# A change to a kernel

A Trainium2 kernel in Tile. Each change is traced through the code before it is run; then its result is given, and at the end why.

## The inputs

From the reference program:

~~~python
D_MODEL = 1024
BATCH = 1
SEQ = 1024
DEPTH = 1
D_MIX = D_MODEL
D_POOL = D_MIX // 2
POOL_WINDOWS = (2, 4, 8, 16)
N_POOL_GROUPS = len(POOL_WINDOWS)
POOL_GROUP = D_POOL // N_POOL_GROUPS
HEAD_DIM = 64
D_ATTN = D_MIX - D_POOL
N_HEADS = D_ATTN // HEAD_DIM
N_KV_HEADS = 2
GQA_GROUP = N_HEADS // N_KV_HEADS
D_KV = N_KV_HEADS * HEAD_DIM
WINDOW = 128
BLOCK = 128
IN_WIDTHS = (D_POOL, D_POOL, D_ATTN, D_KV, D_KV, D_ATTN)
D_IN = sum(IN_WIDTHS)
EPS = 1e-6
NEG_INF = -1e30
CHUNK = 64
Q_BLOCK = 128
H_FOX = 8
H_CHK = 8
W_FOX = H_FOX * HEAD_DIM
W_CHK = H_CHK * HEAD_DIM
LEFT_CHUNKS = 8
MAX_REL = 128
N_REL = 2 * MAX_REL + 1
N_BRANCH = 2
D_FF = 4 * D_MODEL
NEG = -1e30
N_IN = 3 * W_FOX + H_FOX + 3 * W_CHK + N_BRANCH * D_MODEL
SPLITS = tuple(np.cumsum([W_FOX, W_FOX, W_FOX, H_FOX, W_CHK, W_CHK, W_CHK]).tolist())
_drawn_inputs = setup_inputs
def setup_inputs(seed=0):
    out = dict(first_inputs(seed))
    for name, value in second_inputs(seed + 1).items():
        if name != "x":
            out[name + "_2"] = value
    return out
def setup_inputs(seed=0):
    import zlib
    import numpy as np
    out = dict(_drawn_inputs(seed))
    spreads = {}
    factors = {'attn_sinks': 5.432,
     'norm1_2': 8.0,
     'rel_bias_2': 3.264,
     'norm2_2': 3.597,
     'final_norm_2': 2.673}
    for name, (base, spread) in spreads.items():
        noise = np.random.default_rng([zlib.crc32(name.encode()), seed]).standard_normal(out[name].shape)
        drawn = base * np.exp(spread * noise) if base else spread * noise
        out[name] = __import__('jax').numpy.asarray(drawn.astype(out[name].dtype))
    for name, factor in factors.items():
        out[name] = (out[name] * factor).astype(out[name].dtype)
    return out
~~~

## The kernel

This version passes the check below. Parts that the changes do not touch are left out, as marked.

~~~python
import heapq
import math
from collections import deque
from contextlib import ExitStack
import concourse.bass as bass
import concourse.tile as tile
from concourse import mybir
from concourse.masks import make_identity
from concourse._compat import with_exitstack
F32 = mybir.dt.float32
F32R = mybir.dt.float32r
I32 = mybir.dt.int32
# ... lines 13 to 16 left out
D = 1024
# ... lines 18 to 22 left out
class Emit:
    def __init__(self, ctx, tc, a):
        self.tc, self.nc, self.a = tc, tc.nc, a
        pool = lambda n, b, **kw: ctx.enter_context(tc.tile_pool(name=n, bufs=b, **kw))
        self.cp = pool("const", 1)
        self.up = pool("half", NU)
        self.sp = pool("row", 6)
        self.st = pool("stat", 12)
        self.mmp = pool("mm", 2, space=PSUM)
        self.ssp = pool("ss", 1, space=PSUM)
        self.tp = pool("tp", 2, space=PSUM)
        self.op = pool("oo", 2, space=PSUM)
        self.t = 0.0
        self.seq = 0
        self.heap = []
        self.pending = {}
        self.streams = []
        self.dense, self.wide, self.turn = False, False, 0
    def at(self, dt, fn, tag=None):
        self.seq += 1
        heapq.heappush(self.heap, (self.t + dt, self.seq, fn, tag))
        if tag is not None:
            self.pending[tag] = (self.t + dt, self.seq)
    def _pop(self):
        _, q, fn, tag = heapq.heappop(self.heap)
# ... lines 48 to 50 left out
    def need(self, tag):
        while tag in self.pending:
            self._pop()
    def flush(self):
        while self.heap:
            self._pop()
# ... lines 57 to 62 left out
    def u(self, dt=F32, name="u"):
        return self.up.tile([128, 512], dt, name=name, tag="u")
    def row(self, name="r"):
        return self.sp.tile([128, 1040], F32, name=name, tag="r")
    def stat(self, n=4, name="st"):
        return self.st.tile([128, 8], F32, name=name, tag="st")
    def mmt(self):
        self.turn += 1
        if self.wide:
            pool, tag = ((self.mmp, "mm"), (self.op, "O"), (self.tp, "T"))[self.turn % 3]
            return pool.tile([128, 512], F32, name="mm" + tag, tag=tag)
        if self.dense and self.turn % 2:
            return self.op.tile([128, 512], F32, name="mmo", tag="O")
        return self.mmp.tile([128, 512], F32, name="mm", tag="mm")
    def mm(self, out, lhsT, rhs, start, stop, skip=False):
        self.nc.tensor.matmul(out=out, lhsT=lhsT, rhs=rhs, start=start, stop=stop, skip_group_check=skip)
        n = rhs.shape[-1]
        self.pe(max(106.0, n / 2.4 + 3))
# ... lines 81 to 83 left out
    def hi(self, out, in_):
        self.nc.scalar.copy(out, in_)
    def lo(self, out, in0, hi, eng=None):
        (eng or self.nc.vector).tensor_tensor(out=out, in0=in0, in1=hi.bitcast(F32), op=ALU.subtract)
    def rstd(self, ss, n=1):
# ... lines 89 to 93 left out
class Weights:
    def __init__(self, e):
        self.e, self.specs, self.raw, self.parts = e, [], {}, {}
        self.index, self.n_dma, self.n_split = {}, 0, 0
        self.ahead_split, self.ahead_dma = 1, 3
        self.boost = {}
        self.goal, self.next, self.gap = -1, 0.0, 2300.0
        e.streams.append(self)
    def add(self, name, halves):
        self.index[name] = len(self.specs)
        self.specs.append((name, halves))
# ... lines 105 to 107 left out
        tiles = []
        for src, k in self.specs[i][1]:
# ... lines 110 to 112 left out
        self.raw[i] = tiles
# ... lines 114 to 126 left out
    def want(self, i_split, i_dma, goal=-1):
        n = len(self.specs)
        while self.n_dma <= min(max(i_dma, i_split, goal), n - 1):
            self._dma()
        self.goal = max(self.goal, min(goal, n - 1))
        while self.n_split <= min(i_split, n - 1):
            self._split()
    def get(self, name, ahead=None, half=0):
        i = self.index[name]
        a = self.boost.get(half and (name, half) or name, self.ahead_split) if ahead is None else ahead
        self.want(i, i + max(a, self.ahead_dma), i + a)
        return self.parts[name]
    def pop(self, name):
        return self.parts.pop(name)
class Stream:
    def __init__(self, e, gap):
        self.e, self.steps, self.pos, self.goal, self.next, self.gap = e, [], 0, 0, 0.0, gap
        self.mark = {}
        e.streams.append(self)
    def add(self, fn, key=None):
        self.steps.append(fn)
        if key is not None:
            self.mark[key] = len(self.steps)
    def _one(self):
        fn, self.steps[self.pos] = self.steps[self.pos], None
        self.pos += 1
        fn()
    def tick(self):
        if self.pos < min(self.goal, len(self.steps)) and self.e.t >= self.next:
            self._one()
            self.next = self.e.t + self.gap
    def need(self, key, ahead):
        i = self.mark[key]
        while self.pos < i:
            self._one()
        self.goal = max(self.goal, i + ahead)
class Filler:
    def __init__(self, items):
        self.items = deque(items)
        self.left = sum(i[1] for i in items)
        self.done = set()
        self.cur = None
    def step(self):
        while True:
            if self.cur is None:
                if not self.items:
                    return None
                key, _, fn, *ready = self.items[0]
                if ready and not ready[0]():
                    return None
                self.items.popleft()
                self.cur = (key, fn())
            try:
                d = next(self.cur[1])
                self.left -= d
                return d
            except StopIteration:
                self.done.add(self.cur[0])
                self.cur = None
# ... lines 186 to 199 left out
def run(gen):
    for _ in gen:
        pass
class Group:
    def __init__(self, e, kind, h, G, needs=()):
        self.e, self.kind, self.h, self.G, self.needs = e, kind, h, G, needs
        self.qs = list(range(4 * G, 4 * G + 4))
# ... lines 207 to 212 left out
        if kind == "swa":
            banks = [(0, 2), (1, 3)] if G == 0 else [(4, 6), (3, 5, 7)]
        elif G == 0:
            banks = [(0,), (1, 3), (2,)]
        elif kind == "fox":
            banks = [(0,), (1,), (2,), (3,), (4,), (5, 7), (6,)]
        else:
            banks = [(3,), (4,), (2, 0), (5, 7), (1, 6)]
        self.banks = []
        for bank in banks:
# ... lines 223 to 228 left out
        self.tiles = [self.qs[0:2], self.qs[2:4]] if pair else [[i] for i in self.qs]
        self.pair = pair
        self.sb = {}
        self.ready = {}
        self.nb, self.na = len(self.banks), len(self.tiles)
@with_exitstack
def block_kernel(ctx: ExitStack, tc: tile.TileContext, a: dict):
    e = Emit(ctx, tc, a)
    nc = e.nc
    W = Weights(e)
    ctx.enter_context(tc.manual_schedule())
    V, ACT, POOL, SY = nc.vector, nc.scalar, nc.gpsimd, nc.sync
# ... lines 241 to 247 left out
    def rowhalf(w, kt, ch):
        return (w[kt * 128:(kt + 1) * 128, ch * 512:(ch + 1) * 512].unsqueeze(1), 1)
    W.add("k", colunit(w_in, 1536))
    W.add("v", colunit(w_in, 1664))
    W.add("q0", colunit(w_in, 1024))
    for c, n in FILL1:
        if c not in "oh":
            nm, c0 = {"a": ("ag", 1792), "q": ("q", 1024), "u": ("u", 0), "g": ("pg", 512)}[c]
            W.add(nm + n, colunit(w_in, c0 + 128 * int(n)))
    for ch in range(2):
        for j in range(4):
            W.add(f"wo{ch}{j}", [rowhalf(a["w_out"][0], kt, ch) for kt in (2 * j, 2 * j + 1)])
    W.add("va0", colunit(w_in2, 1024, 256))
    W.add("ka0", colunit(w_in2, 512))
    W.add("qa0", colunit(w_in2, 0))
    fill2 = []
    for p in range(8):
# ... lines 265 to 269 left out
        if p == 1:
            fill2.append(("va1", 1024 + 256, "v"))
        if p == 3:
            fill2.insert(len(fill2) - 2, ("vc0", 1544 + 1024, "v"))
        if p == 5:
            fill2.append(("vc1", 1544 + 1024 + 256, "v"))
        for j in range(2):
            fill2.append((f"g{2 * p + j}", 3080 + 128 * (2 * p + j), "g"))
    for name, c, kind in fill2:
        W.add(name, colunit(w_in2, c, 256 if kind == "v" else 128))
# ... lines 280 to 288 stand in the diff
        eng.dma_start(out=r[:, 0:D], in_=x_d[t * 128:(t + 1) * 128, :])
        return r
    gains = cp.tile([128, 3, 8], F32, name="gains")
    def load_gain(i, n):
        SY.dma_start(out=gains[:, i], in_=a[n][0].rearrange("(k p) -> p k", p=128))
    xr = {t: load_x(t, SY) for t in range(2)}
    W.want(-1, 0)
    load_gain(0, "norm_pre")
    xr.update({t: load_x(t, SY) for t in range(2, 4)})
    W.want(-1, 1)
    xr.update({t: load_x(t, SY) for t in range(4, 6)})
    W.want(-1, 2)
# ... lines 301 to 311 left out
    POOL.memset(e.mhalf, -0.5)
    def load_consts():
        load_gain(1, "norm1_2")
        load_gain(2, "norm2_2")
        SY.dma_start(out=sinks, in_=a["attn_sinks"].to_broadcast([128, 8]))
        SY.dma_start(out=dist, in_=a["c_dist"])
        SY.dma_start(out=ratio, in_=a["c_ratio"])
        SY.dma_start(out=pscale, in_=a["pool_scale"][0].rearrange("(k p) -> p k", p=128))
        SY.dma_start(out=fb[:, 0:8], in_=a["forget_bias_2"].to_broadcast([128, 8]))
# ... lines 321 to 324 left out
        POOL.affine_select(out=tri, in_=ones, pattern=[[1, 128]], compare_op=ALU.is_ge, fill=0.0, base=0, channel_multiplier=-1)
        V.tensor_scalar(out=pscale, in0=pscale, scalar1=0.5, scalar2=None, op0=ALU.mult)
        V.tensor_scalar(out=nsinks, in0=sinks, scalar1=-1.0, scalar2=None, op0=ALU.mult)
    def sumsq(src, acc):
        j = e.ssp.tile([128, 1024], F32, name="junk", tag="S")
        n = src.shape[-1]
        ACT.activation(j[:, 0:n], src, AF.Square, accum_out=acc)
# ... lines 332 to 334 left out
            ps = e.tp.tile([128, 512], F32, name="tp", tag="T")
# ... lines 336 to 341 left out
            def f(ps=ps, h=h, l=l, g=g):
                V.scalar_tensor_tensor(out=l, in0=ps, scalar=g, in1=h.bitcast(F32), op0=ALU.mult, op1=ALU.subtract)
# ... lines 344 to 346 left out
        for half in range(2):
            for k in range(KT):
                del hT[key, half, k]
    def g_T(name, half, key, evac, pop=False, ahead=None):
        parts = W.get(name, ahead, half)
        ps = e.mmt()
        for k in range(KT):
            wh, wl = parts[k // 4]
# ... lines 355 to 366 left out
        yield from g_T(name, 1, key, evac, pop=True)
# ... lines 368 to 375 left out
    def split(src, key=None, dt=0.0, store=None, eng=None):
        h, l = e.u(F32R, "sh"), e.u(F32R, "sl")
        e.at(dt, lambda: e.hi(h, src))
        e.at(dt + 600, lambda: e.lo(l, src, h, eng), key)
        return h, l
# ... lines 381 to 391 left out
                def f(q=q, r=r, hi_r=hi_r, lo_r=lo_r, sc=scales[j]):
                    V.scalar_tensor_tensor(out=q[lo_r], in0=ps[r], scalar=sc, in1=q[hi_r].bitcast(F32),
                                           op0=ALU.mult, op1=ALU.subtract)
# ... lines 395 to 419 left out
            def f(kh=kh, kl=kl, r=r, j=j):
                ACT.copy(kh[64:128], ps[r])
                V.tensor_tensor(out=kl[0:64], in0=ps[r], in1=kh[0:64].bitcast(F32), op=ALU.subtract)
# ... lines 423 to 428 left out
    def v_finish1(half):
        ps = e.tp.tile([128, 512], F32, name="tp", tag="T")
# ... lines 431 to 433 left out
        for j in range(2):
            v = e.u(F32R, "v")
            vv = v.rearrange("p (a d) -> p a d", d=128)
            src = ps[:, j * 256:(j + 1) * 256].rearrange("p (a d) -> p a d", d=64)
            ACT.copy(vv[:, :, 0:64], src)
            def f(vv=vv, src=src):
                V.tensor_tensor(out=vv[:, :, 64:128], in0=src, in1=vv[:, :, 0:64].bitcast(F32), op=ALU.subtract)
# ... lines 441 to 445 left out
    def g_V(kind, g, t, last):
        name = f"v{kind[0] if kind == 'chk' else 'a'}{g}"
        parts = W.get(name)
        half, c = t // 4, slice((t % 4) * 128, (t % 4) * 128 + 128)
        ps = e.mmt()
        for k in range(KT):
            wh, wl = parts[k // 2]
# ... lines 453 to 463 left out
        src = ps[:, 0:256].rearrange("p (a d) -> p a d", d=64)
        ACT.copy(vv[:, :, 0:64], src)
        def f():
            V.tensor_tensor(out=vv[:, :, 64:128], in0=src, in1=vv[:, :, 0:64].bitcast(F32), op=ALU.subtract)
# ... lines 468 to 473 left out
    cb, cT = {}, [None]
# ... lines 475 to 483 left out
        POOL.affine_select(out=d[:, w - 128:w], in_=d[:, w - 128:w], pattern=[[-1, 128]], compare_op=ALU.is_ge,
                           fill=NEG, base=0, channel_multiplier=1)
# ... lines 486 to 488 left out
    def att_A(g, n):
        ps = e.ssp.tile([128, 1024], F32, name="S", tag="S")
        todo = [att_S(g, i, ps, 512 * (i % 2) if g.pair else 0) for i in g.tiles[n]]
        t = 100
        for w, f1, f2, f3, i in todo:
# ... lines 494 to 496 left out
            t3 = t + w * 0.83 + 400
# ... lines 498 to 500 left out
    def att_S(g, i, ps, off):
# ... lines 502 to 514 left out
        for half in range(2):
            lo, hi = max(k0, 512 * half), min(k1, 512 * half + 512)
# ... lines 517 to 523 left out
        src = ps[:, k0 + off:k1 + off]
# ... lines 525 to 552 left out
        def f3():
# ... lines 554 to 568 left out
        for kb, qs, o in entries:
# ... lines 570 to 580 left out
        ps = e.tp.tile([128, 512], F32, name="tp", tag="T")
        entries, w = g.banks[n]
        for kb, qs, o in entries:
# ... lines 584 to 597 left out
    def o_done(g):
# ... lines 599 to 602 left out
        dst = OT[kind, p, G]
        tmp = e.u(name="otmp")
        O = g.O
# ... lines 606 to 615 left out
    def steps(groups):
        prev = None
        for g in list(groups) + [None]:
# ... lines 619 to 622 left out
            while ia < na or ib < nb:
                if ib >= nb or (ia < na and ia * nb <= ib * na * 1.25):
                    order.append(("A", ia))
                    ia += 1
                else:
                    order.append(("B", ib))
                    ib += 1
            for w, n in order:
                if w == "A":
                    yield (g.needs if n == 0 else ()), est["S"]
                    att_A(g, n)
                else:
                    t = max([prev.ready[i] for _, qs, _ in prev.banks[n][0] for i in qs] + [est["T"][0]])
                    if n == 2:
                        t = max(t, est["O"][0])
                    yield (), t
                    att_B(prev, n)
            prev = g
        while pts:
            yield (), e.t + 1500
            att_PV()
    def weave(groups, filler, keep):
        n = sum(g.na + g.nb for g in groups) + 2
        for needs, t in steps(groups):
            t0 = e.t
            filler.ensure(needs)
# ... lines 649 to 654 stand in the diff
            sumsq(xt, ss[:, j:j + 1])
        else:
            jn = e.up.tile([128, 1024], mybir.dt.bfloat16, name="junk", tag="u")
            V.scalar_tensor_tensor(out=jn, in0=xt, scalar=1.0, in1=xt, op0=ALU.mult, op1=ALU.mult,
                                   accum_out=ss[:, j:j + 1])
    def prep_scale(r, j, t, eng):
        xt = xr[t][:, 0:D]
        if eng is ACT:
            ACT.activation(xt, xt, AF.Copy, scale=r[:, j:j + 1])
        else:
            V.tensor_scalar(out=xt, in0=xt, scalar1=r[:, j:j + 1], scalar2=None, op0=ALU.mult)
    def transpose_quarter(half, qd, xs, gi, key):
        c = slice(256 * qd, 256 * qd + 256)
        bank = {}
        def some(kk, js):
            if kk not in bank:
                bank[kk] = (e.tp if kk % 2 else e.op).tile([128, 512], F32, name="tq", tag="T" if kk % 2 else "O")
            for k2 in range(2):
                for j in js:
                    k = 2 * kk + k2
                    e.tr(bank[kk][:, 256 * k2 + 128 * j:256 * k2 + 128 * j + 128],
# ... lines 676 to 678 left out
        yield 872.0
        for kk in range(4):
            some(kk, (1,))
            ps = bank[kk]
            for k2 in range(2):
# ... lines 684 to 688 left out
                src = ps[:, 256 * k2:256 * k2 + 256]
                ACT.activation(h[:, c], src, AF.Copy, scale=g)
                def f(h=h, l=l, g=g, src=src):
                    V.scalar_tensor_tensor(out=l[:, c], in0=src, scalar=g, in1=h[:, c].bitcast(F32),
                                           op0=ALU.mult, op1=ALU.subtract)
                e.at(300, f, (key, half, k) if qd else (key, half, k, 0))
            yield 436.0
    def g_Tq(name, half, qd, key, ps):
        parts = W.get(name)
        c2 = slice(256 * qd, 256 * qd + 256)
        for k in range(KT):
            wh, wl = parts[k // 4]
# ... lines 701 to 707 left out
    def interleave(main, side, start, every):
        side, n = side(), 0
        for _ in main:
            t = start()
            if side is not None and t is not None and e.t >= t:
                n += 1
                if n % every == 0:
                    try:
                        next(side)
                    except StopIteration:
                        side = None
        if side is not None:
            run(side)
# ... lines 721 to 738 left out
    for _ in range(2):
        next(kq)
    prep_scale(r2, 0, 2, V)
    for _ in range(3):
# ... lines 743 to 751 left out
    for _ in range(4):
# ... lines 753 to 760 left out
    for _ in range(2):
# ... lines 762 to 775 left out
        SY.dma_start(out=r.rearrange("p (g f) -> p g f", g=4), in_=a["pool_w"][0].rearrange("g p f -> p g f"))
# ... lines 777 to 791 left out
    def pool_sums(g):
        src = ut.pop(g)
# ... lines 794 to 800 left out
        V.tensor_tensor(out=cur[:, 16:32], in0=cur[:, 16:32], in1=ratio[:, 16 * g:16 * g + 16], op=ALU.mult)
        V.scalar_tensor_tensor(out=cur[:, 16:1040], in0=cur[:, 16:1040], scalar=1.0 / w, in1=src[:, 16:1040],
                               op0=ALU.mult, op1=ALU.subtract)
        for half in range(2):
# ... lines 805 to 808 left out
        for half in halves:
# ... lines 810 to 812 left out
            ps = e.tp.tile([128, 512], F32, name="tp", tag="T")
# ... lines 814 to 820 left out
            def f(ps=ps, sg=sg, y=y):
                V.scalar_tensor_tensor(out=y, in0=ps, scalar=pscale[:, g:g + 1], in1=sg, op0=ALU.mult, op1=ALU.mult)
# ... lines 823 to 845 left out
    items = [fill1[c](int(n)) for c, n in FILL1]
# ... lines 847 to 852 left out
    def n_group(ps, lhs, half, t, wparts, kts, ch=None):
        c = slice((t % 4) * 128, (t % 4) * 128 + 128)
        n = len(kts)
        for i, k in enumerate(kts):
            h, l = lhs[k, half]
            wh, wl = wparts[k]
            e.mm(ps, h[:, c], wh, i == 0, False)
            e.mm(ps, h[:, c], wl, False, False)
            e.mm(ps, l[:, c], wh, False, i == n - 1)
            yield 650.0
    gpost = [e.u(name="gp") for _ in range(2)]
    for j in range(2):
        SY.dma_start(out=gpost[j], in_=a["norm_post"][:, 512 * j:512 * j + 512].to_broadcast([128, 512]))
    y0, ssy = {}, {}
    wo_order = [4, 5, 6, 0, 1, 2, 7, 3]
    def out1(ch, ts):
        if ch not in wo:
            wo.clear()
            wp = wo[ch] = {}
            for j in range(4):
                parts = W.get(f"wo{ch}{j}", 3 - j)
                wp[2 * j], wp[2 * j + 1] = parts
                W.pop(f"wo{ch}{j}")
        wp = wo[ch]
        base = W.index[f"wo{ch}3"]
# ... lines 878 to 896 left out
    def out1_evac(ch, t, ps):
# ... lines 898 to 901 left out
        ss = ssy[t]
# ... lines 903 to 907 left out
        xt = x1t.pop(t)
# ... lines 909 to 918 left out
        def f3():
# ... lines 920 to 932 left out
    fl = Filler(items)
# ... lines 934 to 951 left out
    def load_f():
        r = e.u(name="wr")
        SY.dma_start(out=r[:, 0:64].rearrange("p (k f) -> p k f", k=8),
                     in_=w_in2[:, 1536:1544].rearrange("(k p) f -> p k f", p=128))
        ws = [e.u(F32R, "wf") for _ in range(2)]
# ... lines 957 to 969 left out
        ps = e.mmt()
# ... lines 971 to 981 left out
    def decay():
        fps = e.tp.tile([128, 512], F32, name="tp", tag="T")
# ... lines 984 to 1003 left out
        def f3():
# ... lines 1005 to 1009 left out
            cps = e.tp.tile([128, 512], F32, name="tp", tag="T")
# ... lines 1011 to 1028 left out
        cb[h] = [e.u(name="cb") for _ in range(2)]
# ... lines 1030 to 1045 left out
    for _ in range(6):
# ... lines 1047 to 1051 left out
        SY.dma_start(out=r[0:8, 127:383], in_=a["rel_rev"][:, 0:256])
        V.tensor_copy(r[0:8, 0:127], r[0:8, 127:128].to_broadcast([8, 127]))
        SY.dma_start(out=a["e_d"], in_=r[0:8, 0:383])
# ... lines 1055 to 1058 left out
        SY.dma_start(out=b[:, 384:640],
                     in_=a["k_d"][h, 127:127 + 382 * 128].rearrange("(q c) -> q c", c=382)[:, 0:256])
# ... lines 1061 to 1088 left out
    items = []
# ... lines 1090 to 1107 left out
    fl = Filler(items)
# ... lines 1109 to 1122 left out
    weave(groups, fl, 21000.0)
    oT = {}
    orow = {}
    def oa_load(p, G):
        orow[p, G] = e.u(name="oa")
        SY.dma_start(out=orow[p, G], in_=a["o_d"][p, G])
    def o_split():
        for half in range(2):
            for p in range(4):
                e.at(4000 + 2000 * (4 * half + p), lambda half=half, p=p: oT.__setitem__(
                    (p, half), split(orow.pop((p, half)), ("o", p, half))), ("os", p, half))
                oa_load(p, half)
    o_split()
    W.ahead_split = 1
    while fl.step() is not None:
        pass
    e.flush()
    drop_h("h1")
    for half in range(2):
        for p in range(4):
            oT[4 + p, half] = ob.pop((p, half))
    e.dense = True
    gt, mT = {}, {}
    def g_load(j):
        for half in range(2):
# ... lines 1148 to 1159 stand in the diff
                    ps = e.mmt()
                    wh, wl = parts[b]
                    for k in range(4):
                        c = slice(k * 128, k * 128 + 128)
                        e.need(("o", 4 * b + k, half))
                        h, l = oT[4 * b + k, half]
                        e.mm(ps, wh[:, c], h, k == 0, False)
                        e.mm(ps, wh[:, c], l, False, False)
                        e.mm(ps, wl[:, c], h, False, k == 3)
                        yield 650.0
                    g = gt.pop((b, j, half))
                    e.at(50, lambda ps=ps, g=g: V.scalar_tensor_tensor(out=g, in0=g, scalar=1.0, in1=ps,
                                                                       op0=ALU.add, op1=ALU.mult))
# ... lines 1173 to 1219 stand in the diff
                r = e.rstd(ss[:, 2:3])
                xs = e.row("xs")
                for j in range(2):
                    V.tensor_scalar(out=xs[:, 512 * j:512 * j + 512], in0=x2[t, j], scalar1=r, scalar2=None, op0=ALU.mult)
                xs2[t] = xs
                def f4():
# ... lines 1226 to 1285 stand in the diff
            for n, c in (("b1", 2 * q), ("b2", 2 * q + 1)):
                for s in range(2):
                    r = e.u(name="wr")
                    SY.dma_start(out=r.rearrange("p (k f) -> p k f", k=4),
                                 in_=w_up[s * 512:(s + 1) * 512, c * 128:(c + 1) * 128].rearrange("(k p) f -> p k f", p=128))
                    F.raw[q, n, s] = r
        F.source(ld, *((q, n, i) for n in ("b1", "b2") for i in range(2)))
    B11, B21, B12, B22 = ("b1", 0), ("b1", 1), ("b2", 0), ("b2", 1)
    def up_steps(qs):
        sp = lambda q, b, i, last: F.split((q, *b), (q, i), last)
        cm = lambda q, d, x, y: F.comb((q, *d), (q, *x), (q, *y), SUB)
        T3 = ("t3", 0)
        for q in qs:
            sp(q, B11, 1, False)
        for q in qs:
            sp(q, B21, 2, False)
            cm(q, T3, B12, B22), cm(q, B12, B12, B11), cm(q, B11, B22, B12), cm(q, B21, B21, B11)
        for b, i in ((B21, 4), (B12, 5), (B11, 6), (T3, 7), (B22, 3)):
            for q in qs:
                sp(q, b, i, True)
    def up_steps1(q):
        sp = lambda q, b, i, last: F.split((q, *b), (q, i), last)
        cm = lambda d, x, y: F.comb((q, *d), (q, *x), (q, *y), SUB)
        T3 = ("t3", 0)
        if q < 16:
            sp(q, B11, 1, False)
        if q > N0:
            sp(q - 1, B22, 3, True), sp(q - 1, B21, 4, True)
        if q < 16:
            sp(q, B21, 2, False)
            cm(T3, B12, B22), cm(B12, B12, B11), cm(B11, B22, B12)
            sp(q, B11, 6, False), sp(q, B12, 5, True)
            cm(B21, B21, B11)
            F.step(lambda: F.raw.pop((q, *B11)))
            sp(q, T3, 7, True)
    up_steps(range(N0))
    for q in range(N0, 17):
        up_steps1(q)
    n_up = len(F.s.steps)
    ANAME = {1: "11", 2: "12", 3: "s4", 4: "22", 5: "s1", 6: "s2", 7: "s3"}
    def a_load(q, i):
        r = e.u(name="ha")
        SY.dma_start(out=r, in_=hid_d[q, i])
        F.raw[q, "a", i] = r
    def w_load(q, n, j, ch):
# ... lines 1331 to 1363 stand in the diff
        HA[key, k] = (h, l)
        e.at(dt, lambda: e.hi(h, r))
        e.at(dt + 650, lambda: e.lo(l, r, h, eng), ("A", key, k))
    def tr4(half, k, ps=None):
        if ps is None:
            ps = e.tp.tile([128, 512], F32, name="tp", tag="T")
        for j in range(4):
            e.tr(ps[:, j * 128:(j + 1) * 128], xs2[4 * half + j][:, k * 128:(k + 1) * 128], ident)
        return ps
    def prep0():
        for t in range(4):
            e.need(("xs2", t))
        for k in range(KT):
            ps = tr4(0, k)
            key = ("11", k) if k < 4 else ("12", k - 4)
            r = HR[key] = e.u(name="hr")
            h, l = HA[key] = e.u(F32R, "hh"), e.u(F32R, "hl")
            g = gains[:, 2, k:k + 1]
            e.at(50, lambda ps=ps, h=h, g=g: ACT.activation(h, ps, AF.Copy, scale=g))
            e.at(650, lambda ps=ps, r=r, g=g: ACT.activation(r, ps, AF.Copy, scale=g))
            e.at(800, lambda ps=ps, h=h, l=l, g=g: V.scalar_tensor_tensor(
                out=l, in0=ps, scalar=g, in1=h.bitcast(F32), op0=ALU.mult, op1=SUB), ("A", *key))
# ... lines 1386 to 1391 stand in the diff
        for k in range(4):
            if k > 1:
                e.need(("s2", k - 2))
            two = e.ssp.tile([128, 1024], F32, name="S", tag="S") if k % 2 else None
            p21, p22 = (tr4(1, k + 4 * j, None if two is None else two[:, 512 * j:512 * j + 512]) for j in range(2))
            g1, g2 = gains[:, 2, k:k + 1], gains[:, 2, k + 4:k + 5]
            r11, r12 = HR.pop(("11", k)), HR.pop(("12", k))
            x21, s1, s3, s2 = (e.u(name="hr") for _ in range(4))
            h, l = HA["22", k] = e.u(F32R, "hh"), e.u(F32R, "hl")
            stt = lambda out, ps, g, y, op: V.scalar_tensor_tensor(out=out, in0=ps, scalar=g, in1=y, op0=ALU.mult, op1=op)
            e.at(50, lambda p22=p22, h=h, g2=g2: ACT.activation(h, p22, AF.Copy, scale=g2))
            e.at(50, lambda p21=p21, x21=x21, g1=g1: ACT.activation(x21, p21, AF.Copy, scale=g1))
            e.at(800, lambda p21=p21, s3=s3, g1=g1, r11=r11: stt(s3, p21, g1, r11, SUB))
            e.at(1500, lambda p22=p22, s1=s1, g2=g2, x21=x21: stt(s1, p22, g2, x21, ADD))
            e.at(2200, lambda p22=p22, l=l, g2=g2, h=h: stt(l, p22, g2, h.bitcast(F32), SUB), ("A", "22", k))
            e.at(2900, lambda p22=p22, s2=s2, g2=g2, s3=s3: stt(s2, p22, g2, s3, ADD), ("s2", k))
            asplit("s1", k, s1, 2400, POOL)
            asplit("s3", k, s3, 4500, POOL)
            asplit("s2", k, s2, 5500, V)
            e.at(12000 + 1000 * k, lambda r12=r12, s2=s2: V.tensor_tensor(out=r12, in0=r12, in1=s2, op=SUB))
            asplit("s4", k, r12, 14000 + 1000 * k, POOL)
            yield 872.0
        for t in range(4, 8):
            xs2.pop(t)
    def prod(ps, q, i, first=True, ahead=11):
        wh, wl = F.take((q, i), ahead)
        for k in range(4):
            e.need(("A", ANAME[i], k))
# ... lines 1420 to 1429 left out
    def relu2(c, src, q, n, dt=650):
        def f():
            ACT.activation(c, src, AF.Relu)
            ACT.activation(c, c, AF.Square)
            hs[q, n] = c
            if len([1 for x in hs if x[0] == q]) == 4:
                due[0] = max(e.t + 4000, due[0] + 9000)
                e.at(due[0] - e.t, lambda: sums(q))
        e.at(dt, f)
    def sums(q):
        h11, h12, h21, h22 = (hs.pop((q, n)) for n in ("11", "12", "21", "22"))
        s1, s3 = e.u(name="hc"), e.u(name="hc")
        V.tensor_tensor(out=s3, in0=h21, in1=h11, op=SUB)
        V.tensor_tensor(out=s1, in0=h21, in1=h22, op=ADD)
        store(q, 1, h11), store(q, 4, h22), store(q, 5, s1), store(q, 7, s3)
        s2 = h21
        def f():
            V.tensor_tensor(out=s2, in0=h22, in1=s3, op=ADD)
            s4 = e.u(name="hc")
            V.tensor_tensor(out=s4, in0=h12, in1=s2, op=SUB)
            store(q, 2, h12), store(q, 6, s2), store(q, 3, s4)
# ... lines 1451 to 1453 left out
    def vadd(out, ps, sb):
        V.tensor_tensor(out=out, in0=ps, in1=sb, op=ADD)
    def up_first():
        qs = range(N0)
# ... lines 1458 to 1483 left out
            def f(q=q, ps=ps):
                u3 = e.u(name="u3")
                vadd(u3, ps, st[1, q])
                c = st.pop((4, q))
                V.tensor_tensor(out=c, in0=c, in1=u3, op=ADD)
                relu2(c, c, q, "21", 1900)
                V.tensor_tensor(out=u3, in0=st[5, q], in1=u3, op=ADD)
                relu2(u3, u3, q, "22", 3000)
                V.tensor_tensor(out=st[1, q], in0=st[1, q], in1=st.pop((5, q)), op=ADD)
# ... lines 1493 to 1496 left out
            def f(q=q, ps=ps):
                c = st.pop((1, q))
                vadd(c, ps, c)
                relu2(c, c, q, "12")
            e.at(50, f)
    def up_pairs(q0):
# ... lines 1503 to 1506 left out
        def total(q, ps, n, name):
            c = st.pop((n, q))
            vadd(c, ps, c)
            relu2(c, c, q, name, 750)
        for q in range(q0, 17):
            if q == 14:
                F.look = 20
            ahead = 11 if q < 14 else 20
            if q < 16:
                X[q] = e.mmt()
                yield from prod(X[q], q, 1, True, ahead)
                e.at(50, lambda q=q: keep(1, q, X[q]), ("p1", q))
            if q > q0:
                p = q - 1
                e.need(("c22", p))
                yield from prod(Vb[p], p, 3, False, ahead)
                e.at(50, lambda p=p: total(p, Vb.pop(p), 2, "12"))
                e.need(("u3", p))
                yield from prod(X[p], p, 4, False, ahead)
                e.at(50, lambda p=p: relu2(e.u(name="hc"), X.pop(p), p, "21", 0))
            if q < 16:
                Y = e.mmt()
                yield from prod(Y, q, 2, True, ahead)
                e.need(("p1", q))
                e.at(50, lambda q=q, Y=Y: total(q, Y, 1, "11"))
                yield from prod(X[q], q, 6, False, ahead)
                e.at(50, lambda q=q: keep(2, q, X[q]), ("u2", q))
                Vb[q] = e.mmt()
                yield from prod(Vb[q], q, 5, True, ahead)
                e.need(("u2", q))
# ... lines 1537 to 1545 stand in the diff
    run(up_pairs(N0))
    HA.clear()
    acc = {}
    gfin = e.row("gf")
    SY.dma_start(out=gfin[:, 0:D], in_=a["final_norm_2"].unsqueeze(0).to_broadcast([128, D]))
    def x_load(n, t):
# ... lines 1552 to 1583 stand in the diff
            ssf[t] = e.stat(name="ss3")
        xgf[t, ch] = x
        sumsq(x, ssf[t][:, n:n + 1])
    def finish(i, t):
        if i == 2:
            e.at(800, lambda: square(t, 0, acc.pop(("11", t)), 0))
            e.at(2500, lambda: gain(t, 0))
        elif i == 4:
            e.at(800, lambda: square(t + 4, 0, acc.pop(("21", t)), 0))
            e.at(2500, lambda: gain(t + 4, 0))
        elif i == 5:
            e.at(800, lambda: square(t + 4, 1, acc.pop(("22", t)), 1))
            e.at(1700, lambda: root(t + 4))
            e.at(4600, lambda: last(t + 4))
        elif i == 3:
            def f():
                square(t, 1, acc.pop(("12", t)), 1)
                if t == 3:
                    gain(t, 1)
            e.at(800, f)
            e.at(1700, lambda: root(t))
            e.at(4300 if t < 3 else 2000, lambda: last(t, t == 3))
    def gain(row, ch):
        y = e.u(name="xg")
        V.tensor_tensor(out=y, in0=xgf[row, ch], in1=gfin[:, 512 * ch:512 * ch + 512], op=ALU.mult)
        xgf[row, ch] = y
    rsf = {}
    def root(row):
        ss = ssf.pop(row)
        POOL.tensor_tensor(out=ss[:, 2:3], in0=ss[:, 0:1], in1=ss[:, 1:2], op=ADD)
        rsf[row] = e.rstd(ss[:, 2:3])
    def last(row, tail=False):
# ... lines 1616 to 1623 left out
        for ch in (1, 0):
# ... lines 1625 to 1660 left out
~~~

## The check

Each version is built for the chip and then run in the instruction-level simulator with its race detector on. The run must end, and the outputs must be finite and agree with the reference within bounds. A version can fail by a data race, a semaphore race, a deadlock, NaN or inf, wrong values, a read of memory that it has not written, or a refusal by the build. The simulator fills memory that was never written with NaN and refuses most reads of bytes that still belong to an earlier tile. Tile gives a tile its slot at its first write; tiles of one tag take their slots in the order in which the code first writes them, while other ready work may be reordered; a deadlock over slots is found when the kernel is built. The race detector takes semaphore waits and drains, with what follows from them, as order. Queue order serves between TensorE's matmuls and transposes, except in the row-tile case below; on another engine it does not order a compute instruction's write after an earlier compute instruction's read, whatever the distance. It also counts as data races, when nothing orders them, two engines on one PSUM bank and 32-partition quadrant, reads included; two matmuls from different row tiles of one tiling mode into one bank and quadrant; and two Pool instructions in which different Q7 cores both read or both write the same 16 partitions, the cores being counted from each operand's start partition. A wait on an engine's compute instruction covers its earlier compute instructions. Most reads of SBUF or PSUM bytes last written under another tensor's name are refused, padding included.

## Change 1, to the kernel above

~~~diff
--- before.py
+++ after.py
@@ -280,9 +280,6 @@
     for j in range(8):
         wa, wb = a["w_branch_a_2"][0], a["w_branch_b_2"][0]
         W.add(f"ab{j}", [(w[:, j * 128:(j + 1) * 128].rearrange("(k p) f -> p k f", p=128), 4) for w in (wa, wb)])
-    for ch in range(2):
-        for j in range(4):
-            W.add(f"wp{ch}{j}", [rowhalf(a["w_out_2"][0], kt, ch) for kt in (2 * j, 2 * j + 1)])
     cp = e.cp
     def load_x(t, eng):
         r = e.row("x")
@@ -649,6 +646,103 @@
             filler.until(e, t)
             filler.pump((filler.left - keep) / max(n, 1) - (e.t - t0))
             n -= 1
+    class Feed:
+        def __init__(self):
+            self.s = Stream(e, 1500.0)
+            self.raw, self.parts = {}, {}
+            self.loads, self.loaded, self.n_lo = [], 0, 0
+            self.req, self.look, self.of, self.late = [], 5, {}, []
+            self.ready = lambda key: None
+        def source(self, fn, *keys):
+            for k in keys:
+                self.of[k] = len(self.loads) + 1
+            self.loads.append(fn)
+        def step(self, fn, *keys, mark=None):
+            n = max([self.req[-1] if self.req else 0] + [self.of.get(k, 0) for k in keys])
+            self.req.append(n)
+            i = len(self.req) - 1
+            def f():
+                self.load(0, self.req[min(i + self.look, len(self.req) - 1)])
+                n = len(self.late)
+                fn()
+                for _ in range(n):
+                    self.late.pop(0)()
+            self.s.add(f, mark)
+        def load(self, lo, hi):
+            while self.loaded < min(hi, len(self.loads)):
+                self.loads[self.loaded]()
+                self.loaded += 1
+        def ahead(self, n):
+            self.s.goal = max(self.s.goal, n)
+        def split(self, src, dst, last, on_dve=0):
+            def f():
+                self.ready(src)
+                r = self.raw.pop(src) if last else self.raw[src]
+                h, l = e.u(F32R, "fh"), e.u(F32R, "fl")
+                e.hi(h, r)
+                self.n_lo += 1
+                eng = V if self.n_lo * on_dve % 14 < on_dve else POOL
+                self.late.append(lambda: e.lo(l, r, h, eng))
+                self.parts[dst] = (h, l)
+            self.step(f, src, mark=dst)
+        def flush(self, n=0):
+            while len(self.late) > n:
+                self.late.pop(0)()
+        def take(self, key, ahead):
+            self.s.need(key, ahead)
+            self.flush()
+            return self.parts.pop(key)
+        def comb(self, dst, x, y, op, eng=V):
+            def f():
+                if dst not in self.raw:
+                    self.raw[dst] = e.u(name="cb")
+                eng.tensor_tensor(out=self.raw[dst], in0=self.raw[x], in1=self.raw[y], op=op)
+            self.step(f, x, y)
+    ADD, SUB = ALU.add, ALU.subtract
+    ORDER = (1, 6, 7, 4, 2, 5, 3)
+    GOES = {1: "11", 6: "12", 7: "22", 4: "21", 2: "11", 5: "22", 3: "12"}
+    def row_steps(F, qs, more=None):
+        if more is not None:
+            for i in ORDER:
+                for q in qs:
+                    fn, *keys = more(q, i)
+                    F.source(fn, *keys)
+        def sp(q, n, i, last=True):
+            F.split((q, "a", i), (q, "a", i), True, 5)
+            F.split((q, "w", n), (q, "w", i), last, 5)
+        def cm(q, d, x, y):
+            F.comb((q, "w", d), (q, "w", x), (q, "w", y), SUB)
+        for q in qs:
+            sp(q, "11", 1, False)
+        for q in qs:
+            cm(q, "t3", "12", "22"), cm(q, "12", "12", "11"), cm(q, "11", "22", "12"), sp(q, "11", 6, False)
+        for q in qs:
+            sp(q, "t3", 7)
+        for q in qs:
+            cm(q, "11", "21", "11"), sp(q, "11", 4)
+        for i, n in ((2, "21"), (5, "12"), (3, "22")):
+            for q in qs:
+                sp(q, n, i)
+    banks = {}
+    def row_prod(F, i, qs, ahead, gather):
+        for q in qs:
+            F.s.need((q, "w", i), ahead)
+        F.flush()
+        ops = [(F.parts.pop((q, "a", i)), F.parts.pop((q, "w", i))) for q in qs]
+        go_on = i in (6, 7, 4, 3)
+        for t in range(4):
+            tc_ = slice(t * 128, t * 128 + 128)
+            if go_on:
+                e.need(("bank", t))
+            else:
+                banks[t] = e.mmt()
+            ps = banks[t]
+            for j, ((h, l), (wh, wl)) in enumerate(ops):
+                e.mm(ps, h[:, tc_], wh, j == 0 and not go_on, False, go_on)
+                e.mm(ps, h[:, tc_], wl, False, False, go_on)
+                e.mm(ps, l[:, tc_], wh, False, j == len(ops) - 1, go_on)
+                yield 650.0
+            e.at(50, lambda t=t, ps=ps: gather(i, t, ps), ("bank", t))
     def prep_sum(ss, j, t, eng):
         xt = xr[t][:, 0:D]
         if eng is ACT:
@@ -1148,12 +1242,39 @@
             for b in range(2):
                 gt[b, j, half] = e.u(name="gl")
                 SY.dma_start(out=gt[b, j, half], in_=a["g_d"][8 * b + j, half])
+    FO = Feed()
+    FO.look = 8
+    def wo2(q, n, j, ch):
+        r = e.u(name="wr")
+        SY.dma_start(out=r, in_=a["w_out_2"][0][(4 * j + q) * 128:(4 * j + q + 1) * 128, ch * 512:ch * 512 + 512])
+        FO.raw[q, "w", n] = r
+    MORE = {1: (("11", 0, 0),), 6: (("12", 0, 1), ("22", 1, 1)), 4: (("21", 1, 0),)}
+    def out_more(q, i):
+        ws = MORE.get(i, ())
+        return (lambda: [wo2(q, *x) for x in ws], *((q, "w", x[0]) for x in ws))
+    row_steps(FO, range(4), out_more)
+    FO.ready = lambda key: e.need(("ms", key[0])) if key[1] == "a" and key[2] > 1 else None
+    def m_sums(q):
+        m11, m12, m21, m22 = mT.pop((q, 1)), mT.pop((q + 4, 1)), mT.pop((q, 0)), mT.pop((q + 4, 0))
+        s2, s3, s4 = (e.u(name="ms") for _ in range(3))
+        V.tensor_tensor(out=s3, in0=m21, in1=m11, op=SUB)
+        V.tensor_tensor(out=m21, in0=m21, in1=m22, op=ADD)
+        V.tensor_tensor(out=s2, in0=m22, in1=s3, op=ADD)
+        V.tensor_tensor(out=s4, in0=m12, in1=s2, op=SUB)
+        for i, x in {2: m12, 3: s4, 4: m22, 5: m21, 6: s2, 7: s3}.items():
+            FO.raw[q, "a", i] = x
     def merge():
         g_load(0)
         for j in range(8):
             if j < 7:
                 g_load(j + 1)
-            parts = W.get(f"ab{j}", 1 if j < 5 else 4)
+            parts = W.get(f"ab{j}", 1)
+            if j == 5:
+                for q in range(4):
+                    FO.raw[q, "a", 1] = mT[q, 1]
+                FO.load(0, 8)
+            if j > 5:
+                FO.ahead(8 * (j - 5))
             for half in range(2):
                 ps2 = []
                 for b in range(2):
@@ -1173,47 +1294,42 @@
                     ps2.append(g)
                 ga, gb = ps2
                 e.at(800, lambda ga=ga, gb=gb: V.tensor_tensor(out=ga, in0=ga, in1=gb, op=ALU.add))
-                mT[j, half] = split(ga, ("m", j, half), 1600.0)
+                mT[j, half] = ga
+            if j >= 4:
+                e.at(1800, lambda q=j - 4: m_sums(q), ("ms", j - 4))
             W.pop(f"ab{j}")
     run(merge())
     oT.clear()
     x2, ss2, xs2, xs2_t = {}, {}, {}, {}
+    held, rows_free = [], []
     x2_d = nc.dram_tensor("x2_d", (S, D), F32).ap()
     hid_d = nc.dram_tensor("hid_d", (16, 8, 128, 512), F32).ap()
-    def x2_load(ch, t):
+    def out2():
+        for n, i in enumerate(ORDER):
+            if n < 4:
+                for t in range(4):
+                    x2_load(i, t)
+            if n >= 4:
+                F.load(0, n - 3)
+                F.ahead(6 * (n - 4))
+            e.wide = i not in (5, 3)
+            yield from row_prod(FO, i, range(4), 16, out2_gather)
+    def x2_load(i, t):
+        t, ch = where(i, t)
         x2[t, ch] = e.u(name="x2")
         SY.dma_start(out=x2[t, ch], in_=a["x1_d"][t * 128:(t + 1) * 128, ch * 512:(ch + 1) * 512])
-    def out2(ch):
-        wp = {}
-        for t in range(2):
-            x2_load(ch, t)
-        for j in range(4):
-            parts = W.get(f"wp{ch}{j}", 3 - j)
-            wp[2 * j], wp[2 * j + 1] = parts
-            W.pop(f"wp{ch}{j}")
-        base = W.index[f"wp{ch}3"]
-        for t in range(8):
-            if t + 2 < 8:
-                x2_load(ch, t + 2)
-            W.want(0, base + min(5, (t + 1) // 2 + 1), base + min(4 if ch == 0 else 3, (t + 2) // 2))
-            if ch == 1 and t >= 3:
-                F.load(0, min(N0, t - 2))
-                F.ahead(6 * min(N0, t - 3))
-            for k in range(8):
-                e.need(("m", k, t // 4))
-            ps = e.mmt()
-            yield from n_group(ps, mT, t // 4, t, wp, range(8))
-            out2_evac(ch, t, ps)
-            if t == 3 and ch == 1:
-                for k in range(8):
-                    del mT[k, 0]
-    def out2_evac(ch, t, ps):
+    def where(i, t):
+        return t + 4 * (GOES[i][0] == "1"), int(GOES[i][1]) - 1
+    def out2_gather(i, t, ps):
+        t, ch = where(i, t)
         xt = x2[t, ch]
+        V.scalar_tensor_tensor(out=xt, in0=ps, scalar=0.5, in1=xt, op0=ALU.mult, op1=ALU.add)
+        if i not in (4, 2, 5, 3):
+            return
         if ch == 0:
             ss2[t] = e.stat(name="ss2")
         ss = ss2[t]
-        e.at(50, lambda: V.scalar_tensor_tensor(out=xt, in0=ps, scalar=0.5, in1=xt, op0=ALU.mult, op1=ALU.add))
-        e.at(800, lambda: sumsq(xt, ss[:, ch:ch + 1]))
+        e.at(750, lambda: sumsq(xt, ss[:, ch:ch + 1]))
         if ch == 1:
             def f3():
                 POOL.tensor_tensor(out=ss[:, 2:3], in0=ss[:, 0:1], in1=ss[:, 1:2], op=ALU.add)
@@ -1226,60 +1342,12 @@
                     for j in range(2):
                         SY.dma_start(out=x2_d[t * 128:(t + 1) * 128, 512 * j:512 * j + 512], in_=x2.pop((t, j)))
                 e.at(2500, f4)
-            e.at(1700, f3, ("xs2", t))
-            xs2_t[t] = e.t + 4500
-    class Feed:
-        def __init__(self):
-            self.s = Stream(e, 1500.0)
-            self.raw, self.parts = {}, {}
-            self.loads, self.loaded, self.n_lo = [], 0, 0
-            self.req, self.look, self.of, self.late = [], 5, {}, []
-        def source(self, fn, *keys):
-            for k in keys:
-                self.of[k] = len(self.loads) + 1
-            self.loads.append(fn)
-        def step(self, fn, *keys, mark=None):
-            n = max([self.req[-1] if self.req else 0] + [self.of.get(k, 0) for k in keys])
-            self.req.append(n)
-            i = len(self.req) - 1
-            def f():
-                self.load(0, self.req[min(i + self.look, len(self.req) - 1)])
-                n = len(self.late)
-                fn()
-                for _ in range(n):
-                    self.late.pop(0)()
-            self.s.add(f, mark)
-        def load(self, lo, hi):
-            while self.loaded < min(hi, len(self.loads)):
-                self.loads[self.loaded]()
-                self.loaded += 1
-        def ahead(self, n):
-            self.s.goal = max(self.s.goal, n)
-        def split(self, src, dst, last, on_dve=0):
-            def f():
-                r = self.raw.pop(src) if last else self.raw[src]
-                h, l = e.u(F32R, "fh"), e.u(F32R, "fl")
-                e.hi(h, r)
-                self.n_lo += 1
-                eng = V if self.n_lo * on_dve % 14 < on_dve else POOL
-                self.late.append(lambda: e.lo(l, r, h, eng))
-                self.parts[dst] = (h, l)
-            self.step(f, src, mark=dst)
-        def flush(self, n=0):
-            while len(self.late) > n:
-                self.late.pop(0)()
-        def take(self, key, ahead):
-            self.s.need(key, ahead)
-            self.flush()
-            return self.parts.pop(key)
-        def comb(self, dst, x, y, op, eng=V):
-            def f():
-                if dst not in self.raw:
-                    self.raw[dst] = e.u(name="cb")
-                eng.tensor_tensor(out=self.raw[dst], in0=self.raw[x], in1=self.raw[y], op=op)
-            self.step(f, x, y)
+            if t < 6 or rows_free:
+                e.at(1650, f3, ("xs2", t))
+            else:
+                held.append((f3, ("xs2", t)))
+            xs2_t[t] = e.t + 4450
     F = Feed()
-    ADD, SUB = ALU.add, ALU.subtract
     N0 = 3
     for q in range(16):
         def ld(q=q):
@@ -1331,33 +1399,12 @@
         r = e.u(name="wr")
         SY.dma_start(out=r, in_=w_down[(2 * q + j) * 128:(2 * q + j + 1) * 128, ch * 512:(ch + 1) * 512])
         F.raw[q, "w", n] = r
-    ORDER = (1, 6, 7, 4, 2, 5, 3)
-    def down_steps(c):
-        qs = range(4 * c, 4 * c + 4)
-        src = lambda q, i, *w: F.source(lambda: (a_load(q, i), *(w_load(q, *x) for x in w)), (q, "a", i),
-                                        *((q, "w", x[0]) for x in w))
-        more = {1: (("11", 0, 0),), 6: (("12", 0, 1), ("22", 1, 1)), 4: (("21", 1, 0),)}
-        for i in ORDER:
-            for q in qs:
-                src(q, i, *more.get(i, ()))
-        def sp(q, n, i, last=True):
-            F.split((q, "a", i), (q, "a", i), True, 5)
-            F.split((q, "w", n), (q, "w", i), last, 5)
-        def cm(q, d, x, y):
-            F.comb((q, "w", d), (q, "w", x), (q, "w", y), SUB)
-        for q in qs:
-            sp(q, "11", 1, False)
-        for q in qs:
-            cm(q, "t3", "12", "22"), cm(q, "12", "12", "11"), cm(q, "11", "22", "12"), sp(q, "11", 6, False)
-        for q in qs:
-            sp(q, "t3", 7)
-        for q in qs:
-            cm(q, "11", "21", "11"), sp(q, "11", 4)
-        for i, n in ((2, "21"), (5, "12"), (3, "22")):
-            for q in qs:
-                sp(q, n, i)
+    MORE = {1: (("11", 0, 0),), 6: (("12", 0, 1), ("22", 1, 1)), 4: (("21", 1, 0),)}
+    def down_more(q, i):
+        ws = MORE.get(i, ())
+        return (lambda: (a_load(q, i), *(w_load(q, *x) for x in ws)), (q, "a", i), *((q, "w", x[0]) for x in ws))
     for c in range(4):
-        down_steps(c)
+        row_steps(F, range(4 * c, 4 * c + 4), down_more)
     HA, HR = {}, {}
     def asplit(key, k, r, dt, eng):
         h, l = e.u(F32R, "hh"), e.u(F32R, "hl")
@@ -1386,6 +1433,9 @@
             yield 436.0
         for t in range(4):
             xs2.pop(t)
+        rows_free.append(True)
+        for n, (f, tag) in enumerate(held):
+            e.at(50 + 700 * n, f, tag)
     def prep1():
         for t in range(4, 8):
             e.need(("xs2", t))
@@ -1537,9 +1587,7 @@
                 yield from prod(X[q], q, 7, False, ahead)
                 e.at(50, lambda q=q: keep(3, q, X[q]), ("u3", q))
                 e.at(750, lambda q=q: total(q, Vb[q], 3, "22"), ("c22", q))
-    run(out2(0))
-    interleave(out2(1), prep0, lambda: xs2_t.get(3), 2)
-    mT.clear()
+    interleave(out2(), prep0, lambda: xs2_t.get(3), 2)
     interleave(up_first(), prep1, lambda: xs2_t[7], 4)
     e.wide = True
     F.look = 11
@@ -1552,32 +1600,14 @@
         row, ch = {"11": (t, 0), "12": (t, 1), "21": (t + 4, 0), "22": (t + 4, 1)}[n]
         g = acc[n, t] = e.u(name="x2")
         SY.dma_start(out=g, in_=x2_d[row * 128:(row + 1) * 128, 512 * ch:512 * ch + 512])
-    banks = {}
-    GOES = {1: "11", 6: "12", 7: "22", 4: "21", 2: "11", 5: "22", 3: "12"}
     def down_prod(c, i):
-        qs = range(4 * c, 4 * c + 4)
         F.s.gap, F.look = (800.0, 20) if c < 3 else (600.0, 24)
-        for q in qs:
-            F.s.need((q, "w", i), 20 if c < 3 else 40)
-        F.flush()
-        ops = [(F.parts.pop((q, "a", i)), F.parts.pop((q, "w", i))) for q in qs]
-        go_on = i in (6, 7, 4, 3)
-        for t in range(4):
-            tc_ = slice(t * 128, t * 128 + 128)
-            if go_on:
-                e.need(("bank", t))
-            else:
-                banks[t] = e.mmt()
-            ps = banks[t]
-            for j, ((h, l), (wh, wl)) in enumerate(ops):
-                e.mm(ps, h[:, tc_], wh, j == 0 and not go_on, False, go_on)
-                e.mm(ps, h[:, tc_], wl, False, False, go_on)
-                e.mm(ps, l[:, tc_], wh, False, j == 3, go_on)
-                yield 650.0
+        def gather(i, t, ps):
             g = acc[GOES[i], t]
-            e.at(50, lambda ps=ps, g=g: vadd(g, ps, g), ("bank", t))
+            vadd(g, ps, g)
             if c == 3:
                 finish(i, t)
+        yield from row_prod(F, i, range(4 * c, 4 * c + 4), 20 if c < 3 else 40, gather)
     ssf, xgf = {}, {}
     def square(t, ch, x, n):
         if t not in ssf:
~~~

### Trace

1. The diff, hunk by hunk.
 - The `wp{ch}{j}` specs leave `Weights`.
 - `Feed` moves up and gains `ready`; `row_steps`, `banks`, `row_prod` are new shared code.
 - `FO`, `wo2`, `MORE`, `out_more`, `m_sums` are new; they use tag "u".
 - `merge` keeps `mT[j, half] = ga` unsplit, feeds `FO.raw[q, "a", 1]`, and schedules `m_sums`.
 - `out2` becomes seven block products into four PSUM tiles (tags mm, O, T), with 16 `x2` tiles.
 - `held`/`rows_free` delay `f3` for rows 6 and 7 (tag "r", six slots).
 - `down_steps` gives way to `down_more` and the shared `row_steps`, and `down_prod` uses `row_prod`; `finish` moves inside the gather.

2. Does the algebra give A·W? `where` sends block row "1" to tokens t+4, and `m11, m12 = mT.pop((q, 1)), mT.pop((q + 4, 1))` is half 1, so the halves match. `wo2(q, "21", 1, 0)` reads rows (4+q)*128, columns 0..511, which is the lower left block.
 Left sums: s3 = m21-m11, then m21 becomes m21+m22 (s1), s2 = m22+m21-m11 (s3 was taken before m21 was overwritten), s4 = m12-s2.
 Right sums by `cm`: t3 = 12-22, "12" = 12-11 (T1), "11" = 22-T1 (T2), later "11" = 21-T2. Both s3 and t3 are negated, so P7 keeps its sign; product 4 carries the minus sign.

3. Accumulation by `ORDER`. The bank from i=1 goes on through 6, 7, 4: "11" gets P1, "12" P1+P6, "22" P1+P6+P7, "21" that plus product 4. New bank at 2: "11" gets P2. New bank at 5: "22" gets P5; going on with 3, "12" gets P5+P3. All four totals are the Winograd results. The factor `scalar=0.5` is linear, and x1 is added once because `x2` is loaded once per block (n<4 covers blocks 11, 12, 22, 21). Norm work starts at 4, 2, 5, 3, each block's last gather. The values agree.

4. Does a python lookup come too early? At j=4 the last line schedules `m_sums(0)` at +1800, which pops `mT[0,1]`; at j=5 `FO.raw[q, "a", 1] = mT[q, 1]` runs after `g_load` and `W.get` only, with no matmul between to advance time. The body of `_split` is left out; on the printed lines the key is present. Step numbers: 0-7 are the splits for product 1, 8-27 five per q, 28-35 product 7, 36-47 product 4, 48-71 the rest. `FO.ahead(16)` at j=7 reaches step 15, whose only "a" key above 1 is (0,"a",6) at step 11. `ready` needs ("ms",0), scheduled at the end of j=4. q=3 at step 26 comes after merge, when ("ms",3) is registered.

5. In-place weights. Can `cm(q, "11", ...)` overwrite bytes that a late `lo` has yet to read? `f` runs the late entries after the next step's `fn`. The split of (0,"w","11") for product 6 is step 12 and its `lo` is issued after step 13; the overwrite is step 36. The split of w11 for q=3 is step 7, its `lo` after step 8, its overwrite at step 25. The last lows go out by `F.flush()` in `row_prod` before the matmuls. The write after a read across engines is then a tile dependency in program order.

6. PSUM. Turns with `wide`: i=1 takes tags a,b,c,a, then i=2 takes b,c,a,b. The third a tile (i=2, t=2) needs i=1's t=0, whose gather for i=4 was issued long before. At i=5 `e.wide` is false, so the banks lie in O and mm, two each. Products 5 and 3 thus leave T to `tr4` in `prep0`. When does `prep0` start? `xs2_t.get(3)` is set by the gather of i=5, t=3, plus 4450, inside i=3. T's i=2 gathers are issued by then. Between continued products, `e.need(("bank", t))` issues the read of the bank before the next matmul, so Tile orders PE against VectorE on that bank.
 PSUM flags: only the first matmul into each bank of i=1, 2, 5 has start. The Trainium skill's PSUM page says `last_mm` has no effect and that a matmul without the first flag adds where the bit is set; the continued sum holds.

7. Rows. xs for rows 0..5 takes six "r" slots. Rows 6, 7 go to `held` unless `rows_free`. `prep0` appends `rows_free` after its last transposes and schedules `held`. Could row 7's gather come after that? Then `rows_free` is true and it schedules itself directly. `prep1` starts after `interleave(out2(), ...)` has run `prep0` out, so ("xs2",6) and ("xs2",7) are pending before its `e.need`. In the old order rows 4 and 5 also came before `prep0` ended (about 12 us after row 3 against 15 us), so six rows were live there too. `xs2_t[7]` is set by a gather 50 ns after the last product, before the first yield of `up_first`.

8. The "u" slots: NU is left out, so only growth can be judged. Middle of merge j=7, half 0: oT 32, q0-2 sums 18, (3,*) 2, gt 4, ab7 4, w raw 12, t3 1, splits 16: 89. Old at the same point: oT 32, mT 28, gt 4, ab7 4, `wp` splits up to 16: 84. The new peak may exceed NU. Does a wait then close into a cycle? The blocked writers would be ACT's `hi`, a `lo`, or, on VectorE, `m_sums` or the `comb` that writes `t3`. At j=7 the four matmul groups need four banks from mm and O, whose earlier readers were issued on VectorE before; gt for j=7 was loaded at j=6; ab7 was split with goal i+1 at j=6. PE can thus finish half 0 without the blocked engine, and 16 oT tiles come free.
 At j=6, `m_sums(1)` meets about 80, under the old peak. No cycle shows.

9. The slots later. In out2 at i=6: P1 16 ending, P6 16, left blocks 20, weights 16, x2 8: 76, and P1 drains as later splits come. At i=3's end, at most: x2 8, `prep0` 24, F raw 12, F splits with t3 12, P3 16: 72. These lie below the merge peak.

10. Down path. `finish` now starts 50 ns later from within `gather`, after `vadd`; the order square, root, last is kept. `qs`, `ahead` and `j == len(ops) - 1` equal the old 3. The loads and keys of `down_more` equal the old `src`.

11. Engines. `lo` on Pool reads SBUF only, whole 128 partitions, so each core keeps its own partitions. The gather has one PSUM input, which the PSUM page of the Trainium skill allows for VectorE.
 Names removed: no printed line still asks for `wp`; `n_group` stays in use by `out1`.

12. Weighing. The values, bank order and row gating close. The riskiest new access is the slot use of the `FO` splits and `m_sums` late in merge, which the release of oT half 0 in j=7 relieves. The remaining doubt is a slot deadlock, since NU is unseen. The forecast is a pass.

Verdict before the run: it passes the check (chance of passing: 75 in 100).

### Result

The version passed the check. It also gave the right result on a Trainium2 chip.

## Why change 1 passed

A near version deadlocked:

~~~text
DeadlockException: Deadlock detected!
Tile xs_12310 (needed by I-12311, InstTensorScalarPtr from kernel.py::1338) is waiting for a slot of tag 'r' of pool 'row' (bufs=6); all of that tag's slots are held by xs_12095, xs_12135, xs_12169, xs_12200, xs_12227, xs_12263.
Tile tp_12328 (needed by I-12329, InstMatmult from kernel.py::82) is waiting for a slot of tag 'T' of pool 'tp' (bufs=2); all of that tag's slots are held by tp_12288, tp_12316.
If the tiles on a line above must be live at the same time, raise bufs= for their tag or give some of them another tag.
  line 1680, in kernel: with _tile.TileContext(nc) as tc:
~~~

From that version to this one:

~~~diff
--- before.py
+++ after.py
@@ -1302,4 +1302,5 @@
     oT.clear()
     x2, ss2, xs2, xs2_t = {}, {}, {}, {}
+    held, rows_free = [], []
     x2_d = nc.dram_tensor("x2_d", (S, D), F32).ap()
     hid_d = nc.dram_tensor("hid_d", (16, 8, 128, 512), F32).ap()
@@ -1342,5 +1343,8 @@
                         SY.dma_start(out=x2_d[t * 128:(t + 1) * 128, 512 * j:512 * j + 512], in_=x2.pop((t, j)))
                 e.at(2500, f4)
-            e.at(1650, f3, ("xs2", t))
+            if t < 6 or rows_free:
+                e.at(1650, f3, ("xs2", t))
+            else:
+                held.append((f3, ("xs2", t)))
             xs2_t[t] = e.t + 4450
     F = Feed()
@@ -1430,4 +1434,7 @@
         for t in range(4):
             xs2.pop(t)
+        rows_free.append(True)
+        for n, (f, tag) in enumerate(held):
+            e.at(50 + 700 * n, f, tag)
     def prep1():
         for t in range(4, 8):
~~~

It could most easily have broken at the seventh `xs`. Pool "row" has six "r" slots, and `prep0` pops rows 0 to 3 only after transposing all eight k.

In `out2`, products 5 and 3 finish rows 0–3, then 4–7. Rows now end after 12 matmuls instead of the old 24, so row 6 can reach its `f3` while `prep0` is under way.

`if t < 6 or rows_free:` leaves rows 6 and 7 to the `else`, which puts them in `held` unless `prep0` has already finished. `prep0` schedules them after its last transposes, following `rows_free.append(True)`. The rest of `prep0` is run out before `prep1`, so the tags that `prep1` needs are pending.

The near version scheduled every `f3` at once. Its message shows both waits: `xs_12310` for "r", held by six `xs` tiles, and `tp_12328` for "T", held by two `tp` tiles. The likely cycle: VectorE stops at the `tensor_scalar` writing row 6. Behind it stand the VectorE subtractions that read the T banks. The remaining transposes therefore cannot run, and rows 0–3 stay live.

The slot rule comes from the message. VectorE's fixed order comes from the kernel's `tc.manual_schedule()`; the Trainium skill's TensorE page also calls its queue strict FIFO. Tile found that deadlock while building, so nothing of it reached a chip; this version also ran correctly on one.

The trace in hindsight. Step 7 decided it: it counted six "r" slots, saw rows 6 and 7 go to `held`, and checked that they are released before `prep1`. It did not follow the cycle through VectorE and the T banks, and step 12 ranked the "u" slots as riskier.

Recounted: the 72 steps of `FO`, the 89 and 84 "u" tiles, and the banks by turn all agree.

Step 8 rested on the unseen `NU`, step 4 partly on the unseen `_split`, and step 7 on the left-out start of `up_first` and on estimated times (12 against 15 us). The result settles the doubt over "u" slots: the build found no cycle.

To carry over. When a change makes row tiles finish sooner than the consumer that frees their slots, count the tiles first written before that release. Then check whether the write that must wait stands, on an engine held to code order, ahead of work the consumer needs.
